# A change to a kernel

A Trainium2 kernel in raw Bass. Each change is traced through the code before it is run; then its result is given, and at the end why.

## The inputs

From the reference program:

~~~python
D_MODEL = 1024
BATCH = 1
SEQ = 256
DEPTH = 2
GRID_W = 64
CTX_LEN = 256
Q_BLOCK = 128
EPS = 1e-6
ROPE_BASE = 10000.0
N_MOD = 6
SC_WIDTH = D_MODEL // 2
SC_IN = 3 * SC_WIDTH
SC_KERNEL = 3
MLA_V = 128
MLA_NOPE = 128
MLA_ROPE = 64
MLA_HEADS = (D_MODEL - SC_WIDTH) // MLA_V
MLA_Q_RANK = 3 * D_MODEL // 8
MLA_KV_RANK = D_MODEL // 4
EVEN_IN = SC_IN + MLA_Q_RANK + MLA_KV_RANK + MLA_ROPE
MLA_SCALE = (MLA_NOPE + MLA_ROPE) ** -0.5
DIFF_WIDTH = 3 * D_MODEL // 4
DIFF_HEAD = 64
DIFF_HEADS = DIFF_WIDTH // (2 * DIFF_HEAD)
DIFF_SCALE = DIFF_HEAD ** -0.5
FNET_WIDTH = D_MODEL - DIFF_WIDTH
FNET_GROUPS = 4
FNET_GROUP_DIM = FNET_WIDTH // FNET_GROUPS
ODD_IN = 3 * DIFF_WIDTH + FNET_WIDTH
D_FF = ((8 * D_MODEL // 3 + 127) // 128) * 128
N_EXPERTS = 8
TOP_K = 2
kernel_name = 'hybrid_diffusion_conv_mla_diffattn_fnet_moe'
_drawn_inputs = setup_inputs
def setup_inputs(seed: int = 0) -> dict:
    key = jax.random.key(seed)
    ks = iter(list(jax.random.split(key, 32)))
    ne, no = (DEPTH + 1) // 2, DEPTH // 2
    D, F, E = D_MODEL, D_FF, N_EXPERTS
    def nrm(shape, std):
        return std * jax.random.normal(next(ks), shape, jnp.float32)
    def gain(shape):
        return 1.0 + nrm(shape, 0.02)
    return {
        'x': nrm((BATCH, SEQ, D), 1.0),
        'c': nrm((BATCH, D), 1.0),
        'ctx': nrm((BATCH, CTX_LEN, D), 1.0),
        'c_ctx': nrm((D,), 1.0),
        'ev_mod_w': nrm((ne, D, N_MOD * D), 0.5 * D ** -0.5),
        'ev_mod_b': nrm((ne, N_MOD * D), 0.02),
        'ev_norm_g': gain((ne, 4, D)),
        'ev_w_in': nrm((ne, D, EVEN_IN), D ** -0.5),
        'ev_conv_w': nrm((ne, SC_KERNEL, SC_WIDTH), SC_KERNEL ** -0.5),
        'ev_q_norm_g': gain((ne, MLA_Q_RANK)),
        'ev_w_uq': nrm((ne, MLA_Q_RANK, MLA_HEADS * (MLA_NOPE + MLA_ROPE)), MLA_Q_RANK ** -0.5),
        'ev_kv_norm_g': gain((ne, MLA_KV_RANK)),
        'ev_w_ukv': nrm((ne, MLA_KV_RANK, MLA_HEADS * (MLA_NOPE + MLA_V)), MLA_KV_RANK ** -0.5),
        'ev_w_out': nrm((ne, D, D), D ** -0.5),
        'ev_ffn_gate': nrm((ne, D, F), D ** -0.5),
        'ev_ffn_up': nrm((ne, D, F), D ** -0.5),
        'ev_ffn_down': nrm((ne, F, D), F ** -0.5),
        'od_mod_w': nrm((no, D, N_MOD * D), 0.5 * D ** -0.5),
        'od_mod_b': nrm((no, N_MOD * D), 0.02),
        'od_norm_g': gain((no, 4, D)),
        'od_w_in': nrm((no, D, ODD_IN), D ** -0.5),
        'od_lambda': nrm((no, 4, DIFF_HEAD), 0.1),
        'od_subln_g': gain((no, 2 * DIFF_HEAD)),
        'od_w_out': nrm((no, D, D), D ** -0.5),
        'od_router': nrm((no, D, E), D ** -0.5),
        'od_exp_gate': nrm((no, E, D, F), D ** -0.5),
        'od_exp_up': nrm((no, E, D, F), D ** -0.5),
        'od_exp_down': nrm((no, E, F, D), F ** -0.5),
    }
def setup_inputs(seed=0):
    import zlib
    import numpy as np
    out = dict(_drawn_inputs(seed))
    spreads = {}
    factors = {'ev_q_norm_g': 4.879, 'ev_kv_norm_g': 7.227, 'od_subln_g': 4.159}
    for name, (base, spread) in spreads.items():
        noise = np.random.default_rng([zlib.crc32(name.encode()), seed]).standard_normal(out[name].shape)
        drawn = base * np.exp(spread * noise) if base else spread * noise
        out[name] = __import__('jax').numpy.asarray(drawn.astype(out[name].dtype))
    for name, factor in factors.items():
        out[name] = (out[name] * factor).astype(out[name].dtype)
    return out
~~~

## The kernel

This version passes the check below. Parts that the changes do not touch are left out, as marked.

~~~python
import math
from contextlib import ExitStack
import concourse.bass as bass
import numpy as np
from concourse import mybir
ALU = mybir.AluOpType
ACT = mybir.ActivationFunctionType
AX = mybir.AxisListType
F32 = mybir.dt.float32
F32R = mybir.dt.float32r
I32 = mybir.dt.int32
P = 128
D = 1024
KD = D // P
TL = 256
T = 512
FF = 2816
NF = FF // P
NE = 8
# ... lines 20 to 27 left out
PIECE = 2048
N_MOD = 48
MOD_FIRST, MOD_WIN = 8, 18
WIN = 9
S_WOUT, S_GU, S_DOWN, S_OIN, S_OOUT, S_MOE = 57, 61, 83, 94, 104, 108
# ... lines 33 to 38 stand in the diff
OIN_COLUMNS = (0, 1, 2, 9, 3, 4, 5, 6, 7, 8)
SLOTS = 11
SPLITS = 3
def s_win(p):
    return MOD_FIRST + 3 * p
def s_mod(n):
    if n < MOD_FIRST:
        return n
    m = n - MOD_FIRST
    return MOD_FIRST + 3 * (m // 2) + 1 + m % 2 if m < MOD_WIN else MOD_FIRST + WIN + MOD_WIN + m - MOD_WIN
# ... lines 49 to 52 left out
NORM_MODS, ATT_MODS, OUT_MODS, GAP_MODS = 12, 31, 35, 40
# ... lines 54 to 72 left out
LATENT, CONTEXT, ALL = (0, TL), (TL, T), (0, T)
NORM_DIM = {N_Q: QR * P, N_KV: KVR * P}
NORM_COLS = {N_EYL: LATENT, N_E2L: LATENT, N_EYC: CONTEXT, N_E2C: CONTEXT, N_EFL: LATENT, N_EFC: CONTEXT, N_O1L: LATENT,
# ... lines 76 to 96 left out
def halves_of(n):
    lo, hi = NORM_COLS.get(n, ALL)
# ... lines 99 to 103 left out
def rinv_free(n):
    lo, hi = NORM_COLS.get(n, ALL)
# ... lines 106 to 147 left out
def build(nc, x_d, vec_d, cst_d, rope_d, dft_d, uq_d, ukv_d, w_d, out_d):
    sent = nc.dram_tensor("sent", (NE * SLOTS_OF, D), F32).ap()
    back = nc.dram_tensor("back", (NE * SLOTS_OF, D), F32).ap()
    with ExitStack() as ctx:
        def sb(name, shape, dt=F32):
            return ctx.enter_context(nc.sbuf_tensor(name, shape, dt))
        sems = {}
        def sem(name):
            if name not in sems:
# ... lines 157 to 163 stand in the diff
        al = sb("al", [P, KD, T], F32R)
        sh = sb("sh", [P, 2, T], F32R)
        sl = sb("sl", [P, 2, T], F32R)
        x = sb("x", [P, KD, T])
        cst = sb("cst", [P, 5, P])
        ident, ones, tri, iota, rot = (cst[:, i, :] for i in range(5))
        rope = sb("rope", [P, 2, TL])
        vec = sb("vec", [P, NVEC])
# ... lines 172 to 182 stand in the diff
        def area(at, *dims):
            n = int(np.prod(dims))
            v = raw[:, H0 + at:H0 + at + n]
            if len(dims) == 2:
                v = v.rearrange("p (a b) -> p a b", a=dims[0])
# ... lines 188 to 194 stand in the diff
        q_pe = area(2048, HEADS // 2, T)
        cu = area(4096, HEADS * 2, 258).rearrange("p (c s) t -> p c s t", s=2)
        k_nope = area(4096, HEADS, T)
        v_e = area(6144, 4, T)
        uq = area(8192, QR, 768)
        ukv = area(10496, KVR, 1024)
# ... lines 201 to 213 stand in the diff
        q_o = area(0, DH, TL)
        k_o = area(1536, DH, T)
        v_o = area(4608, 4, 768)
        f_o = area(7680, 2, TL)
        mid = area(8192, 4, 256)
        dftc = area(9216, 256)
        dftt = area(9472, 4, 256)
        o_o = area(10496, DH, TL)
        pr_o = area(12032, 2, 2, T)
        pt_o = area(14080, 2, T)
        shiftB = area(14336, 4, 256)
        tok = area(12288, 2, D)
# ... lines 226 to 240 left out
        def vc(name, a=0, b=None):
            o, w = VEC[name]
            return vec[:, o + a:o + (w if b is None else b)]
# ... lines 244 to 254 left out
        landed = [sem(f"landed{i}") for i in range(SLOTS)]
# ... lines 256 to 261 left out
        mod_used = sem("mod_used")
        cond_ready, modv_ready, scales_ready = map(sem, ("cond_ready", "modv_ready", "scales_ready"))
# ... lines 264 to 284 left out
        def _(sp):
            sp.dma_start(vec[:, :], vec_d).then_inc(vecs_loaded, 16)
            for p, (kind, i) in enumerate(RING):
# ... lines 288 to 305 left out
                if p >= EARLY_SLOTS:
# ... lines 307 to 309 left out
                    else:
                        sp.wait_ge(mod_used, j + 1)
# ... lines 312 to 327 left out
            def load(J, turns, first):
                with sp.Fori(0, turns) as e:
                    for r in range(PER_EXPERT):
                        sp.wait_ge(w_lo, PER_EXPERT * e + (MAIN + J + r - SLOTS + 1))
                        sp.dma_start(slot((J + r) % SLOTS),
                                     w_d[bass.ds(PER_EXPERT * e + (S_MOE + first + r), 1)].rearrange("o p n -> (o p) n")
                                     ).then_inc(landed[(J + r) % SLOTS], 16)
                for i in range(first + PER_EXPERT * turns, PIECES):
                    J_i = J - first + i
                    sp.wait_ge(w_lo, MAIN + J_i - SLOTS + 1)
                    at = i if i < PIECES - 1 else i + 2
                    sp.dma_start(slot(J_i % SLOTS), w_d[S_MOE + at]).then_inc(landed[J_i % SLOTS], 16)
# ... lines 340 to 352 left out
        def _(act):
            chain = [0]
            def link(ins):
                chain[0] += 1
                ins.then_inc(sem("act_chain"), 1)
                act.wait_ge(sem("act_chain"), chain[0])
# ... lines 359 to 386 left out
            def root(n):
# ... lines 388 to 393 left out
                act.activation(rinv[:, cols], ps[:, bank_of(n), 0:cols.stop - cols.start], ACT.Ln, bias=eps[:, 0:1],
# ... lines 395 to 397 left out
            def modulate(n, layer, which, shift, k, b):
                modv = (mod0, mod1)[layer]
                act.wait_ge(t_ready, T_AT[n, k] + 1)
                hs = halves_of(n)
                for i, c in enumerate(hs):
                    act.activation(b[:, i * TL:(i + 1) * TL], b[:, i * TL:(i + 1) * TL], ACT.Identity,
                                   bias=modv[:, shift + k, c:c + 1], scale=scl[:, layer, which, k, c:c + 1]).then_inc(mod_h, 1)
                act.wait_ge(mod_h, MOD_H_BEFORE[n] + len(hs) * (k + 1))
# ... lines 406 to 433 stand in the diff
            for p in range(WIN):
# ... lines 435 to 442 left out
                act.activation(dst[0], ps[:, bank, :], ACT.Copy)
                act.activation(dst[1], ps[:, bank + 1, :], ACT.Copy).then_inc(evac_act, 1)
            act.wait_ge(evac_act, evacs(("w", 8), "act"))
# ... lines 446 to 459 stand in the diff
                if n % 4 == 3 and n < 12:
# ... lines 461 to 464 left out
                act.activation(dst, ps[:, n % 4, :], ACT.Copy).then_inc(sem("proj_ready"), 1)
            def attention(name, units, exp, out, begun=None):
                s_ = lambda k: sem(f"{name}_{k}")
                for i in range(len(units) + 3):
# ... lines 469 to 475 left out
                    if 2 <= i <= len(units) + 1:
# ... lines 477 to 481 left out
                        pt, bank = (pt_e, 2) if name == "mla" else (pt_o, 4)
                        act.activation(pt[:, u % 2, 0:n], ps[:, bank + u % 2, 0:n], ACT.Copy).then_inc(s_("pt"), 1)
# ... lines 484 to 491 stand in the diff
                return act.activation(pr_e[:, i % 2, 0:n], ps[:, i % 2, 0:n], ACT.Exp, bias=small[:, 16 + i:17 + i],
                                      scale=MLA_SCALE, accum_out=small[:, 32 + i:33 + i])
            def out_e(u):
                h, j, _, _ = units[u]
                act.activation(ah[:, HEADS + h, j * P:(j + 1) * P], ps[:, 4 + u % 2, 0:P], ACT.Copy
                               ).then_inc(sem("mla_ohi"), 1)
            attention("mla", units, exp_e, out_e)
            def out_unit(u):
# ... lines 500 to 505 left out
                act.activation(y_e[:, 2 * p:2 * p + 2, h * TL:(h + 1) * TL], ps[:, u % 4, :].rearrange("p (a b) -> p a b", a=2),
                               ACT.Copy).then_inc(evac_act, 1)
# ... lines 508 to 510 left out
            def gu_half(u):
# ... lines 512 to 518 left out
                act.activation(tmp[u % 2][:, TL:T], ps[:, (8 + u) % 4, 0:TL], ACT.Silu).then_inc(sem("silu"), 1)
            modulate_e2 = lambda n, k: modulate(n, 0, 2, 24, k, tmp[k % 2][:, 0:TL])
            out_unit(0)
            out_unit(1)
# ... lines 523 to 532 stand in the diff
                    split(M_GU)
            out_unit(6)
            for k in range(6, KD):
                stream_square(N_E2L, k)
# ... lines 537 to 550 stand in the diff
                modulate_e2(N_E2C, k)
# ... lines 552 to 557 left out
            def hidden_hi(f):
# ... lines 559 to 564 left out
                act.activation(sh[:, f % 2, :], hid[:, f, :], ACT.Copy).then_inc(sem("hid_hi"), 1)
            for m in range(3, NF):
# ... lines 567 to 573 left out
                act.activation(tmp[m % 2], ps[:, 2 * (m % 2), :], ACT.Silu).then_inc(sem("silu"), 1)
# ... lines 575 to 592 left out
            def project(p):
                act.wait_ge(w_used, M_OIN + p + 1)
                bank = evac_banks(("i", p))[0]
                if p == OIN_F:
                    act.activation(f_o[:, :, :], ps[:, bank:bank + 2, 0:TL], ACT.Copy).then_inc(evac_act, 1)
                elif p >= OIN_V:
                    c = (p - OIN_V) * 256
                    act.activation(v_o[:, :, c:c + 256],
                                   ps[:, bank:bank + 2, :].rearrange("p b (t n) -> p (b t) n", t=2),
                                   ACT.Copy).then_inc(evac_act, 1)
                elif p >= OIN_K:
                    j = 2 * (p - OIN_K)
                    act.activation(k_o[:, j:j + 2, :], ps[:, bank:bank + 2, :], ACT.Copy).then_inc(evac_act, 1)
                else:
                    act.activation(q_o[:, 2 * p:2 * p + 2, :], ps[:, bank:bank + 2, 0:TL], ACT.Copy, scale=-DIFF_SCALE).then_inc(evac_act, 1)
            for k in range(KD):
                sub_square(k, 0)
# ... lines 610 to 616 stand in the diff
                next_square(N_O1L, k)
# ... lines 618 to 631 stand in the diff
            for k in range(4, KD):
# ... lines 633 to 645 stand in the diff
                split(M_OIN + p + 1)
                if p == 9:
                    act.wait_ge(sem("four_ps"), 1)
                    act.activation(mid[:, :, :].rearrange("p a b -> p (a b)"),
                                   ps[:, 6:8, :].rearrange("p a b -> p (a b)"), ACT.Copy).then_inc(sem("four_mid"), 1)
# ... lines 651 to 653 left out
            def last_piece():
                project(OIN - 1)
                act.wait_ge(sem("four_ps"), 2)
                act.activation(ah[:, 6:8, 0:TL], ps[:, 6, :].rearrange("p (a b) -> p a b", a=2), ACT.Copy
                               ).then_inc(sem("four_hi"), 1)
            ounits = diff_units()
            def exp_o(i):
                for m in range(2):
                    ins = act.activation(pr_o[:, i % 2, m, :], ps[:, 2 * ((i + 1) % 2) + m, :], ACT.Exp,
                                         bias=small[:, 16 + 2 * i + m:17 + 2 * i + m], scale=-1.0,
                                         accum_out=small[:, 40 + 2 * i + m:41 + 2 * i + m])
                return ins
            def out_o(u):
                h, j, _, _ = ounits[u]
                act.activation(o_o[:, h, j * P:(j + 1) * P], ps[:, 6 + u % 2, 0:P], ACT.Copy).then_inc(sem("diff_out"), 1)
# ... lines 669 to 687 left out
            for h in range(DH):
# ... lines 689 to 691 left out
                act.activation(ah[:, h, 0:TL], o_o[:, h, :], ACT.Copy).then_inc(sem("o_hi"), 1)
            def first_split(j):
                act.wait_ge(landed[j], 16 * (early_landings[j] + 1))
                act.wait_ge(w_used, MAIN - SPLITS + j + 1)
                for h in range(2):
                    act.activation(wh[:, j, half(h)], slot(j)[:, half(h)], ACT.Copy).then_inc(w_hi, 1)
            for p in range(4):
                s = M_OOUT + p
                split(s + 2)
                if p == 0:
                    act.wait_ge(sem("shift_ps"), 1)
                    act.activation(shiftB.rearrange("p a b -> p (a b)"), ps[:, 6:8, :].rearrange("p a b -> p (a b)"),
                                   ACT.Copy).then_inc(sem("shift_ready"), 1)
# ... lines 705 to 707 left out
                act.activation(y_o[:, 2 * p:2 * p + 2, :], ps[:, bank:bank + 2, 0:TL], ACT.Copy).then_inc(evac_act, 1)
# ... lines 709 to 711 left out
            for k in range(KD):
                squares(N_O2, lambda k: x[:, k, 0:TL], lambda k: act.wait_ge(res_done, 4 * KD + k + 1), chunks=(k,))
                act.activation(scaled_x[:, k, :], x[:, k, 0:TL], ACT.Copy, scale=scl[:, 1, 2, k, 0:1]).then_inc(sem("x_scaled"), 1)
            root(N_O2)
            act.wait_ge(sem("top_ready"), 1)
            for t in range(2):
                act.activation(ex[:, t, :], L[:, t, :], ACT.Exp, bias=neg_top[:, t:t + 1]).then_inc(sem("ex_ready"), 1)
# ... lines 719 to 727 left out
            def gathered(count):
                act.wait_ge(sem("xe_ps"), count)
                act.activation(xeh[:, :, :].rearrange("p a b -> p (a b)"),
                               ps[:, 6:8, :].rearrange("p a b -> p (a b)"), ACT.Copy).then_inc(sem("xe_h"), 1)
            def experts(no):
                at = Pass(no)
                def split_next(e, j):
                    J = at.J + j
                    act.wait_ge(landed[J % SLOTS], 3 * 16 * e + 16 * (early_landings[J % SLOTS] + J // SLOTS + 1))
                    act.wait_ge(w_used, PER_EXPERT * e + at.used + max(j - SPLITS + 1, 0))
                    for h in range(2):
                        act.activation(wh[:, J % SPLITS, piece_half(h)], slot(J % SLOTS)[:, piece_half(h)], ACT.Copy).then_inc(w_hi, 1)
# ... lines 740 to 744 left out
                def hidden_hi(e, g):
                    act.wait_ge(sem("hid_T"), 11 * e + (at.turned + g + 1))
                    act.activation(sh[:, g % 2, 0:256], ps[:, 5, 0:256], ACT.Copy).then_inc(sem("hT_hi"), 1)
# ... lines 748 to 780 left out
            def output(no):
# ... lines 782 to 799 left out
                act.activation(last_row[:, 1, 0:512], last_row[:, 1, 0:512], ACT.Copy, scale=out_rinv[:, 1:2]).then_inc(sem("y_norm_act"), 1)
# ... lines 801 to 807 left out
        def _(dve):
            chain = [0]
            def link(ins):
                chain[0] += 1
                ins.then_inc(sem("dve_chain"), 1)
                dve.wait_ge(sem("dve_chain"), chain[0])
            done = [0]
            def split(upto):
                while done[0] <= min(upto, MAIN - 1):
                    s = done[0]
                    for h in range(2):
                        dve.wait_ge(w_hi, 2 * s + h + 1)
                        ins = dve.tensor_tensor(wl[:, s % SPLITS, half(h)], slot(ring_slot("main", s))[:, half(h)],
                                                wh[:, s % SPLITS, half(h)].bitcast(F32), ALU.subtract)
                    ins.then_inc(w_lo, 1)
# ... lines 823 to 826 left out
            def counted(n, k, ins):
                assert T_AT[n, k] == turned[0]
                turned[0] += 1
                ins.then_inc(t_ready, 1)
# ... lines 831 to 851 left out
            def residual_add(n, layer, which, k, b):
                dve.wait_ge(t_ready, T_AT[n, k] + 1)
                for i, c in enumerate(halves_of(n)):
                    dve.scalar_tensor_tensor(
                        out=x[:, k, c * TL:(c + 1) * TL], in0=b[:, i * TL:(i + 1) * TL],
                        scalar=scl[:, layer, which, k, c:c + 1], in1=x[:, k, c * TL:(c + 1) * TL],
                        op0=ALU.mult, op1=ALU.add).then_inc(res_done, 1)
            def residual(n, src, layer, which):
                inverse(n)
                W = len(halves_of(n))
                for k in range(KD + 1):
# ... lines 863 to 866 left out
                    if k:
                        residual_add(n, layer, which, k - 1, tmp[(k - 1) % 2])
# ... lines 869 to 881 stand in the diff
                                                scalar=1.0, in1=vc(f"norm{layer}", 16 * which, 16 * which + 16),
                                                op0=ALU.add, op1=ALU.mult)
            def scale_post(layer, which, chunk):
                modv = (mod0, mod1)[layer]
                return dve.tensor_tensor(flat(scl[:, layer, which, :, :]), flat(modv[:, chunk:chunk + KD, :]),
                                         vc(f"norm{layer}", 16 * which, 16 * which + 16), ALU.mult)
            dve.memset(condP, 0.0).then_inc(sem("cond_cleared"), 1)
            dve.memset(eps[:, :], EPS).then_inc(consts_set, 1)
            link(dve.memset(flat(area(4096, HEADS * 2, 258)), 0.0))
            dve.wait_ge(vecs_loaded, 16)
# ... lines 892 to 900 stand in the diff
            link(dve.tensor_scalar(small[:, 8:9], vc("subln"), 1.0 - LAM_INIT, None, ALU.mult))
            split(0)
# ... lines 903 to 909 stand in the diff
            for k in range(KD):
                dve.wait_ge(mod_hi, k + 1)
                dve.tensor_tensor(al[:, k, :], xn[:, k, :], ah[:, k, :].bitcast(F32), ALU.subtract).then_inc(mod_lo, 1)
            def conv(c):
                t = tmp[c % 2].rearrange("p (s t) -> p s t", s=2)
                w = lambda j: vc("conv", 4 * j + c, 4 * j + c + 1)
# ... lines 916 to 960 left out
            def rotate(dst, turned, w, signal, buf, heads):
                t = tmp[buf][0:w, 0:heads * TL].rearrange("p (h t) -> p h t", h=heads)
                for h in range(heads):
                    dve.tensor_tensor(t[:, h, :], turned[:, h, :], sinb[0:w, :], ALU.mult)
                    ins = dve.tensor_tensor(dst[:, h, :], dst[:, h, :], cosb[0:w, :], ALU.mult)
                link(ins)
                dve.tensor_tensor(dst, dst, t, ALU.add).then_inc(signal, 1)
# ... lines 968 to 974 left out
            def attention(name, units, scale, scaled, out, begun=None):
# ... lines 976 to 978 left out
                for i in range(len(units) + 3):
                    if i < len(units):
# ... lines 981 to 987 left out
                        if name == "diff":
                            dve.tensor_reduce(small[:, cols], src, AX.X, ALU.min).then_inc(s_("negmax"), 1)
                        else:
                            link(dve.tensor_reduce(small[:, cols], src, AX.X, ALU.max))
                            dve.tensor_scalar(small[:, cols], small[:, cols], -scale, None, ALU.mult).then_inc(s_("negmax"), 1)
# ... lines 993 to 996 left out
                    if 1 <= i <= len(units):
# ... lines 998 to 1000 left out
                        link(dve.reciprocal(small[:, cols], small[:, cols]))
                        scaled(u).then_inc(s_("probs"), 1)
            units = mla_units()
            def scaled_e(i):
                n = units[i][2]
                return dve.tensor_scalar(pr_e[:, i % 2, 0:n], pr_e[:, i % 2, 0:n], small[:, 32 + i:33 + i], None, ALU.mult)
            def out_e(u):
                h, j, _, _ = units[u]
                cols = slice(j * P, (j + 1) * P)
                dve.wait_ge(sem("mla_ohi"), u + 1)
# ... lines 1011 to 1017 stand in the diff
            scale_post(0, 3, 40).then_inc(scales_ready, 1)
# ... lines 1019 to 1045 left out
            modulate(N_E2C, beside)
            for u in range(2, 6):
# ... lines 1048 to 1054 stand in the diff
            link(dve.tensor_tensor(lower, iota[:, None, 0:NE].broadcast_to([P, NE, NE]),
                                   iota[:, 0:NE, None].broadcast_to([P, NE, NE]), ALU.is_lt))
            weighed = vc("norm0").rearrange("p (k e) -> p k e", k=KD)
            link(dve.tensor_tensor(weighed, router, mod1[:, 24:24 + KD, 0:1].broadcast_to([P, KD, NE]), ALU.mult))
            dve.tensor_reduce(router_shift, weighed.rearrange("p k e -> p e k"), AX.X, ALU.add).then_inc(sem("router_shift"), 1)
# ... lines 1060 to 1102 left out
            dve.memset(small[:, 9:10], 0.0).then_inc(sem("y2_used"), 1)
            split(M_OIN + 3)
            def beside(k):
# ... lines 1106 to 1112 stand in the diff
            for p in range(OIN_F, OIN):
                split(M_OIN + p + 2)
# ... lines 1115 to 1117 left out
                if p == 7:
                    dve.tensor_tensor(diag, ident[:, None, :].broadcast_to([P, KD, P]),
                                      mod1[:, 24:24 + KD, 0:1].broadcast_to([P, KD, P]), ALU.mult).then_inc(sem("diag_ready"), 1)
# ... lines 1121 to 1147 left out
            def first_split(j):
                for h in range(2):
                    dve.wait_ge(w_hi, 2 * (MAIN + j) + h + 1)
                    ins = dve.tensor_tensor(wl[:, j, half(h)], slot(j)[:, half(h)], wh[:, j, half(h)].bitcast(F32), ALU.subtract)
                ins.then_inc(w_lo, 1)
# ... lines 1153 to 1185 left out
            for t in range(2):
                ins = dve.tensor_scalar(sel[:, t, :], iota, rank[:, t, 0:1], -1.0, ALU.subtract, ALU.is_equal)
            ins.then_inc(sem("sel_ready"), 1)
# ... lines 1189 to 1206 left out
            for t in range(2):
                ins = dve.tensor_scalar(back_sel[:, t, :], iota, rank[:, t, NE - 1:NE], -1.0, ALU.subtract, ALU.is_equal)
            link(ins)
            for t in range(2):
                ins = dve.tensor_scalar(back_sel[:, t, :], back_sel[:, t, :], ex[:, t, NE - 1:NE], None, ALU.mult)
            ins.then_inc(sem("back_sel"), 1)
# ... lines 1213 to 1217 left out
            dve.tensor_reduce(gate_first, ex, AX.X, ALU.add).then_inc(sem("gates_ready"), 1)
# ... lines 1219 to 1221 left out
            def sum_rows(count):
# ... lines 1223 to 1227 left out
                for t in range(2):
                    dve.wait_ge(sem("rows_summed"), summed_rows[0] + t + 1)
                    dve.scalar_tensor_tensor(out=last_row[:, t, :], in0=last_row[:, t, :], scalar=gate_last[:, t:t + 1],
                                             in1=first_row[:, t, :], op0=ALU.mult, op1=ALU.add).then_inc(sem("rows_summed"), 1)
                summed_rows[0] += 4
            def first_gathered():
                for h in range(2):
                    dve.wait_ge(sem("first_xe_h"), h + 1)
                    part = slice(4 * h, 4 * h + 4)
# ... lines 1237 to 1242 left out
            def experts(no):
                at = Pass(no)
                def split_next(e, j):
                    J = at.J + j
                    for h in range(2):
                        dve.wait_ge(w_hi, 2 * PER_EXPERT * e + (2 * (MAIN + J) + h + 1))
                        ins = dve.tensor_tensor(wl[:, J % SPLITS, piece_half(h)], slot(J % SLOTS)[:, piece_half(h)],
                                                wh[:, J % SPLITS, piece_half(h)].bitcast(F32), ALU.subtract)
                    ins.then_inc(w_lo, 1)
# ... lines 1252 to 1323 left out
        def _(pool):
# ... lines 1325 to 1333 left out
            rows = lambda c: bass.IndirectOffsetOnAxis(ap=rows_of[:, c:c + 1], axis=0)
# ... lines 1335 to 1337 left out
            for c in range(SENT):
                pool.indirect_dma_start(sent[:, :], rows(c), tok[:, c % 2, :], None).then_inc(sem("rows_moved"), 16)
# ... lines 1340 to 1366 left out
            pool.wait_ge(w_lo, MAIN + PIECES - SLOTS + 2)
# ... lines 1368 to 1379 left out
        def _(pe):
# ... lines 1381 to 1402 left out
            def out_pieces(first, W, n, ready=None):
                for p in range(4):
                    piece(first + p, W, None if p else ready)
                    if p:
# ... lines 1407 to 1427 stand in the diff
                         for b in evac_banks(e)]
# ... lines 1429 to 1470 left out
            pe.wait_ge(cond_ready, 1)
            mod_piece(0)
            mod_piece(1)
            pe.wait_ge(sem("cst_loaded"), 16)
# ... lines 1475 to 1500 stand in the diff
            for g in range(HEADS // 2):
# ... lines 1502 to 1513 left out
            for n, parts in enumerate(jobs):
# ... lines 1515 to 1517 left out
                    pe.wait_ge(t_ready, T_AT[N_KV, KVR - 1] + 1)
# ... lines 1519 to 1524 stand in the diff
            def attention(name, units, scores, pv, pr, filler, begun=0, ahead=0):
                s_ = lambda k: sem(f"{name}_{k}")
                tb, ob = (2, 4) if name == "mla" else (4, 6)
                pt = pt_e if name == "mla" else pt_o
# ... lines 1529 to 1532 left out
                for i in range(len(units) + 3):
                    if begun <= i < (2 + ahead if ahead else len(units)):
                        score(i)
                    filler(i)
# ... lines 1537 to 1557 left out
            pe.wait_ge(sem("proj_ready"), len(jobs))
# ... lines 1559 to 1566 stand in the diff
                r = slice(64 * (h % 2), 64 * (h % 2) + 64)
                return pe.matmul(ps[:, i % 2, 0:n], q_pe[r, h // 2, j * P:(j + 1) * P], k_pe[r, k0:k0 + n],
                                 start=False, stop=True)
# ... lines 1570 to 1576 stand in the diff
            stream_sum = lambda k: (lambda: sum_square(N_E2L, k))
# ... lines 1578 to 1583 left out
            for u, (p, h) in enumerate(OUT_UNITS):
# ... lines 1585 to 1587 left out
                if u == 2:
                    pe.wait_ge(scales_ready, 2)
# ... lines 1590 to 1597 stand in the diff
                sum_square(N_E2C, k - 1)
# ... lines 1599 to 1605 stand in the diff
                half_piece(M_GU + m, (8 + u) % 4, h,
# ... lines 1607 to 1629 left out
            pe.wait_ge(sem("y2_dve"), 2)
            mod_piece(GAP_MODS)
            sum_squares(N_EFC, range(2, KD))
            sum_squares(N_O1L)
            filler(GAP_MODS + 1)
            filler(GAP_MODS + 2)
            pe.wait_ge(sem("y2_dve"), 4)
            def turn(t):
                src = q_o[:, 2 * t:2 * t + 2, :] if t < 3 else k_o[:, 2 * t - 6:2 * t - 4, 0:TL]
                pe.wait_ge(evac_act, evacs(("i", t if t < 3 else t - 3 + OIN_K), "act"))
                if t >= 2:
# ... lines 1641 to 1644 left out
            def latent_chunk(k):
                pe.wait_ge(mod_lo, MOD_BEFORE[N_O1L] + k + 1)
                if k in (2, 5):
                    filler(GAP_MODS + 2 + (k + 1) // 3)
# ... lines 1649 to 1664 left out
            for p in range(OIN):
# ... lines 1666 to 1668 left out
                    sum_squares(N_O1C, range(4))
# ... lines 1670 to 1676 stand in the diff
                    pe.wait_ge(sem("router_shift"), 1)
# ... lines 1678 to 1689 left out
            for c in range(2):
                for n in range(4):
                    t, part = n // 2, n % 2
# ... lines 1693 to 1757 left out
            def experts(no):
# ... lines 1759 to 1784 left out
                def body(e, order, turn):
                    for q, (kind, g, half) in enumerate(order):
                        J = at.J + 2 + q
# ... lines 1788 to 1883 left out
    both = np.stack([np.cos(a), -np.sin(a)]) / norm
    dft[:, 256:] = both.reshape(2, 2, P, TL).transpose(2, 1, 0, 3).reshape(P, 1024)
    return cst, rope, dft
def kernel(x, c, ctx, c_ctx, ev_mod_w, ev_mod_b, ev_norm_g, ev_w_in, ev_conv_w, ev_q_norm_g, ev_w_uq,
# ... lines 1888 to 1914 left out
    at = S_WOUT
    g, u = (A(v)[0].reshape(D, NF, 1, P) for v in (ev_ffn_gate, ev_ffn_up))
    for part in (_columns(A(ev_w_out)[0]), _columns(np.concatenate([g, u], 2).reshape(D, 2 * FF)), _rows(A(ev_ffn_down)[0]),
                 _columns(A(od_w_in)[0]), _columns(A(od_w_out)[0])):
# ... lines 1919 to 1922 left out
    for e in range(NE):
        both = np.stack([gate[e].reshape(D, NF, P), up[e].reshape(D, NF, P)], 2)
        both = both.reshape(2, 4, P, 11, 512).transpose(3, 0, 2, 1, 4).reshape(11, 2, P, PIECE)
        rows = _rows(down[e])
# ... lines 1927 to 1945 left out
~~~

## The check

Each version is built for the chip and then run in the instruction-level simulator with its race detector on. The run must end, and the outputs must be finite and agree with the reference within bounds. A version can fail by a data race, a semaphore race, a deadlock, NaN or inf, wrong values, a read of memory that it has not written, or a refusal by the build. The simulator fills memory that was never written with NaN and refuses most reads of bytes that still belong to an earlier tile.

## Change 1, to the kernel above

~~~diff
--- before.py
+++ after.py
@@ -33,6 +33,7 @@
 PER_EXPERT = 33
 AHEAD = 3
 MOD_LAYER0 = 24
+JOINT = 4
 M_WOUT, M_GU, M_DOWN, M_OIN, M_OOUT, MAIN = 9, 13, 35, 46, 56, 60
 MOE_STREAM = 2 + NE * PER_EXPERT + AHEAD
 EARLY_SLOTS = 3
@@ -157,7 +158,7 @@
                 sems[name] = ctx.enter_context(nc.semaphore(name))
             return sems[name]
         ps = ctx.enter_context(nc.psum_tensor("ps", [P, 8, 512], F32))
-        raw = sb("raw", [P, SLOTS * PIECE])
+        raw = sb("raw", [P, SLOTS * PIECE + 2 * (JOINT - 1)])
         wh = sb("wh", [P, SPLITS, PIECE], F32R)
         wl = sb("wl", [P, SPLITS, PIECE], F32R)
         ah = sb("ah", [P, KD, T], F32R)
@@ -172,11 +173,11 @@
         mod0 = sb("mod0", [P, 48, 2])
         mod1 = sb("mod1", [P, 48, 2])
         scl = sb("scl", [P, 2, 4, KD, 2])
-        eps = sb("eps", [P, 1])
         rinv = sb("rinv", [P, T])
         sq = sb("sq", [P, 2, T])
         t2 = sb("t2", [P, T])
         small = sb("small", [P, 96])
+        eps = small[:, 92:93]
         ints = sb("ints", [P, 5], I32)
         rows_of, cnt = ints[:, 0:4], ints[:, 4:5]
         H0 = EARLY_SLOTS * PIECE
@@ -188,7 +189,7 @@
             if len(dims) == 3:
                 v = v.rearrange("p (a b c) -> p a b c", a=dims[0], b=dims[1])
             return v
-        t3 = area(15872, T)
+        t3 = area(15872 + 2 * (JOINT - 1), T)
         tmp = [t2[:, :], t3]
         b_gate = area(0, HEADS, T)
         q_nope = area(0, HEADS, T)
@@ -201,13 +202,16 @@
         zq = area(12544, QR, T)
         zkv = area(14080, KVR, T)
         k_pe = area(15104, T)
-        condP = area(15616, KD, 32)
+        condP = area(15616, 2 * (JOINT - 1) + KD * 32)
+        def cond_columns(k, j):
+            at = 2 * (JOINT - 1) + 32 * k - 2 * j
+            return condP[:, at:at + 32]
         pr_e = area(12544, 2, T)
         pt_e = area(13568, 2, T)
         xn = area(8192, KD, T)
         mod_row_at = [area(2048, 2, 256), area(8192, 2, 256)]
-        mod_row = lambda n: mod_row_at[0 if n < NORM_MODS else 1][:, n % 2, :]
-        pick_rows = small[:, 92:94]
+        mod_row = lambda q: mod_row_at[0 if JOINT * q < NORM_MODS else 1][:, q % 2, :]
+        pick_rows = small[:, 64:64 + 2 * JOINT]
         y_e = area(0, KD, T)
         hid = area(0, NF, T)
         y2_e = area(11264, KD, T)
@@ -406,28 +410,24 @@
                 act.activation(ah[:, k, cols_of(n)], b[:, 0:len(hs) * TL], ACT.Copy).then_inc(mod_hi, 1)
             act.wait_ge(vecs_loaded, 16)
             act.wait_ge(sem("cond_cleared"), 1)
-            act.activation(condP[:, :, 0:2], vc("cond").rearrange("p (k c) -> p k c", k=KD), ACT.Silu).then_inc(cond_ready, 1)
+            act.activation(condP[:, 2 * (JOINT - 1):].rearrange("p (k m) -> p k m", k=KD)[:, :, 0:2], vc("cond").rearrange("p (k c) -> p k c", k=KD), ACT.Silu).then_inc(cond_ready, 1)
             act.preload_act_table_set(LN_EXP)
-            def rows(n):
-                act.wait_ge(mod_used, n + 1)
-                if n >= 2:
-                    act.wait_ge(sem("mod_cols"), n - 1)
-                act.activation(mod_row(n), ps[:, 6 + n % 2, 0:256], ACT.Copy).then_inc(sem("mod_rows"), 1)
-            rows(0)
-            rows(1)
+            def rows(q):
+                act.wait_ge(mod_used, JOINT * q + JOINT)
+                if q >= 2:
+                    act.wait_ge(sem("mod_cols"), q - 1)
+                act.activation(mod_row(q), ps[:, 6 + q % 2, 0:256], ACT.Copy).then_inc(sem("mod_rows"), 1)
             act.wait_ge(sem("lam_sums"), 1)
             act.activation(small[:, 2:4], ps[:, 5, 0:2], ACT.Exp).then_inc(sem("lam_exp"), 1)
-            rows(2)
             act.wait_ge(x_loaded, 16)
             for k in range(KD):
                 square(N_E1, k, x[:, k, :])
-                if k % 2 and k > 1:
-                    rows(2 + k // 2)
+                if k == 5:
+                    rows(0)
             act.wait_ge(consts_set, 1)
             split(0)
             root(N_E1)
-            for n in range(MOD_FIRST - 2, MOD_FIRST):
-                rows(n)
+            rows(1)
             act.wait_ge(scales_ready, 1)
             for k in range(KD):
                 modulate(N_E1, 0, 0, 0, k, xn[:, k, :])
@@ -446,14 +446,11 @@
             squares(N_Q, lambda k: zq[:, k, :], chunks=range(QR))
             squares(N_KV, lambda k: zkv[:, k, :], chunks=range(KVR))
             root(N_Q)
-            rows(MOD_FIRST)
-            rows(MOD_FIRST + 1)
             for c in range(HEADS):
                 act.wait_ge(sem("conv_ready"), c + 1)
                 act.activation(ah[:, c, :], b_gate[:, c, :], ACT.Copy).then_inc(sem("conv_hi"), 1)
             root(N_KV)
-            for n in range(MOD_FIRST + 2, NORM_MODS):
-                rows(n)
+            rows(2)
             dsts = ([q_nope[:, h, :] for h in range(HEADS)] + [q_pe[:, g, :] for g in range(HEADS // 2)]
                     + [k_nope[:, h, :] for h in range(HEADS)] + [v_e[:, t, :] for t in range(4)])
             for n, dst in enumerate(dsts):
@@ -484,8 +481,8 @@
                     if i >= 3:
                         act.wait_ge(s_("pv"), i - 2)
                         out(i - 3)
-                    if name == "mla":
-                        rows(NORM_MODS + i)
+                    if name == "mla" and (NORM_MODS + i) % JOINT == JOINT - 1:
+                        rows((NORM_MODS + i) // JOINT)
             units = mla_units()
             def exp_e(i):
                 n = units[i][2]
@@ -523,10 +520,10 @@
             split(M_WOUT + 3)
             for u in range(2, 5):
                 out_unit(u)
-                rows(ATT_MODS + u - 2)
+                if u == 3:
+                    rows(7)
             root(N_EYL)
             out_unit(5)
-            rows(OUT_MODS - 1)
             for k in range(6):
                 stream_square(N_E2L, k)
                 if k == 3:
@@ -537,14 +534,13 @@
             root(N_E2L)
             split(M_GU + 1)
             out_unit(7)
-            rows(OUT_MODS)
+            rows(8)
             root(N_EYC)
-            rows(OUT_MODS + 1)
             for k in range(KD):
                 modulate_e2(N_E2L, k)
                 stream_square(N_E2C, k)
-                if k in (0, 2, 4):
-                    rows(OUT_MODS + 2 + k // 2)
+                if k == 4:
+                    rows(9)
             split(M_GU + 2)
             root(N_E2C)
             for k in range(KD):
@@ -610,7 +606,6 @@
             sub_square(0, 1)
             sub_square(1, 1)
             root(N_EFL)
-            rows(GAP_MODS)
             for k in range(2, KD):
                 sub_square(k, 1)
             for k in range(KD):
@@ -618,14 +613,12 @@
                 if k == 5:
                     root(N_EFC)
             root(N_O1L)
-            rows(GAP_MODS + 1)
             for k in range(KD):
                 modulate(N_O1L, 1, 0, 0, k, tmp[k % 2])
-                if k in (0, 4, 7):
-                    rows(GAP_MODS + 2 + (k + 1) // 4)
+                if k == 4:
+                    rows(10)
             split(M_OIN + 2)
             project(0)
-            rows(GAP_MODS + 5)
             for k in range(4):
                 next_square(N_O1C, k)
             split(M_OIN + 3)
@@ -633,13 +626,12 @@
                 next_square(N_O1C, k)
                 if k == 5:
                     project(1)
-                    rows(GAP_MODS + 6)
             root(N_O1C)
             for k in range(KD):
                 modulate(N_O1C, 1, 0, 0, k, tmp[k % 2])
                 if k == 3:
                     project(2)
-                    rows(N_MOD - 1)
+                    rows(11)
                     split(M_OIN + 4)
             project(OIN_F)
             for p in range(OIN_K, OIN):
@@ -869,13 +861,13 @@
             def flat(v):
                 return v.rearrange("p a b -> p (a b)")
             def take_modulation(layer, lo, hi):
-                modv = (mod0, mod1)[layer][:, 2 * lo:2 * hi, :].rearrange("p (i a c) s -> p i a c s", a=2, c=2)
-                bias = vc(f"mod_b{layer}", 4 * lo, 4 * hi).rearrange("p (i a c s) -> p i a c s", a=2, c=2, s=2)
+                split_quads = lambda v: v.rearrange("p (i a m) -> p i a m", a=2, m=4 * JOINT)
+                modv = split_quads((mod0, mod1)[layer][:, 2 * lo:2 * hi, :].rearrange("p n s -> p (n s)"))
+                bias = split_quads(vc(f"mod_b{layer}", 4 * lo, 4 * hi))
                 c0 = 256 + 48 * layer + 2 * lo
                 for a in range(2):
-                    part = ps[:, 6 + a, c0:c0 + 2 * (hi - lo)].rearrange("p (i c s) -> p i c s", c=2, s=2)
-                    ins = dve.tensor_tensor(modv[:, :, a, :, :], part, bias[:, :, a, :, :], ALU.add)
-                    link(ins)
+                    part = ps[:, 6 + a, c0:c0 + 2 * (hi - lo)].rearrange("p (i m) -> p i m", m=4 * JOINT)
+                    link(dve.tensor_tensor(modv[:, :, a, :], part, bias[:, :, a, :], ALU.add))
             def scale_pre(layer, which, chunk):
                 modv = (mod0, mod1)[layer]
                 return dve.scalar_tensor_tensor(out=flat(scl[:, layer, which, :, :]), in0=flat(modv[:, chunk:chunk + KD, :]),
@@ -892,9 +884,9 @@
             lam = vc("lam").rearrange("p (a b) -> p a b", b=2)
             dve.tensor_tensor(small[0:64, 0:2], lam[0:64, :, 0], lam[0:64, :, 1], ALU.mult).then_inc(sem("lam_prod"), 1)
             dve.wait_ge(sem("cst_loaded"), 16)
-            link(dve.tensor_tensor(pick_rows, ident[:, 0:2], ident[:, 32:34], ALU.add))
-            link(dve.tensor_tensor(pick_rows, pick_rows, ident[:, 64:66], ALU.add))
-            dve.tensor_tensor(pick_rows, pick_rows, ident[:, 96:98], ALU.add).then_inc(sem("pick_ready"), 1)
+            link(dve.tensor_tensor(pick_rows, ident[:, 0:2 * JOINT], ident[:, 32:32 + 2 * JOINT], ALU.add))
+            link(dve.tensor_tensor(pick_rows, pick_rows, ident[:, 64:64 + 2 * JOINT], ALU.add))
+            dve.tensor_tensor(pick_rows, pick_rows, ident[:, 96:96 + 2 * JOINT], ALU.add).then_inc(sem("pick_ready"), 1)
             dve.wait_ge(sem("lam_exp"), 1)
             link(dve.tensor_tensor(small[:, 6:7], small[:, 3:4], small[:, 2:3], ALU.subtract))
             link(dve.tensor_scalar(small[:, 7:8], small[:, 6:7], -LAM_INIT, None, ALU.add))
@@ -903,7 +895,7 @@
             inverse(N_E1)
             for k in range(KD):
                 if k == 5:
-                    dve.wait_ge(sem("mod_cols"), MOD_FIRST)
+                    dve.wait_ge(sem("mod_cols"), MOD_FIRST // JOINT)
                     take_modulation(0, 0, MOD_FIRST)
                     scale_pre(0, 0, 8).then_inc(scales_ready, 1)
                 normed(N_E1, x[:, k, :], xn[:, k, :], k)
@@ -1011,7 +1003,8 @@
                 dve.tensor_tensor(al[:, HEADS + h, cols], ps[:, 4 + u % 2, 0:P], ah[:, HEADS + h, cols].bitcast(F32),
                                   ALU.subtract).then_inc(sem("mla_out"), 1)
             attention("mla", units, MLA_SCALE, scaled_e, out_e)
-            dve.wait_ge(sem("mod_cols"), ATT_MODS)
+            dve.wait_ge(sem("mod_cols"), ATT_MODS // JOINT)
+            dve.wait_ge(mod_used, ATT_MODS)
             take_modulation(0, MOD_FIRST, MOD_LAYER0)
             link(scale_post(0, 1, 16))
             link(scale_pre(0, 2, 32))
@@ -1048,7 +1041,7 @@
                 gu_half(u)
                 if u >= 3:
                     split(M_GU + u)
-            dve.wait_ge(sem("mod_cols"), GAP_MODS)
+            dve.wait_ge(sem("mod_cols"), GAP_MODS // JOINT)
             take_modulation(1, 0, GAP_MODS - MOD_LAYER0)
             link(scale_pre(1, 0, 8))
             link(scale_post(1, 1, 16))
@@ -1106,7 +1099,7 @@
                 if k == 4:
                     split(M_OIN + 4)
             modulate(N_O1C, beside)
-            dve.wait_ge(sem("mod_cols"), N_MOD)
+            dve.wait_ge(sem("mod_cols"), N_MOD // JOINT)
             take_modulation(1, GAP_MODS - MOD_LAYER0, N_MOD - MOD_LAYER0)
             link(scale_pre(1, 2, 32))
             scale_post(1, 3, 40).then_inc(sem("last_scales"), 1)
@@ -1407,21 +1400,22 @@
                         sum_squares(n, (2 * p - 2, 2 * p - 1))
                 sum_squares(n, (6, 7))
             def mod_piece(n):
+                q, j = divmod(n, JOINT)
                 pe.wait_ge(*ring_landed("mod", n))
-                if n >= 2:
-                    pe.wait_ge(sem("mod_rows"), n - 1)
+                if j == 0 and q >= 2:
+                    pe.wait_ge(sem("mod_rows"), q - 1)
                 w = slot(ring_slot("mod", n))
                 for k in range(KD):
-                    j = 32 * (k % 4)
-                    mm = pe.matmul(ps[j:j + 32, 6 + n % 2, 0:256], condP[:, k, :], w[:, k * 256:(k + 1) * 256],
-                                   start=(k < 4), stop=(k >= 4))
+                    at = 32 * (k % 4)
+                    mm = pe.matmul(ps[at:at + 32, 6 + q % 2, 0:256], cond_columns(k, j), w[:, k * 256:(k + 1) * 256],
+                                   start=(j == 0 and k < 4), stop=(j == JOINT - 1 and k >= 4))
                 mm.then_inc(mod_used, 1)
-            def mod_cols(n):
-                pe.wait_ge(sem("mod_rows"), n + 1)
+            def mod_cols(q):
+                pe.wait_ge(sem("mod_rows"), q + 1)
+                at = 256 + 48 * (JOINT * q // MOD_LAYER0) + 4 * JOINT * (q % (MOD_LAYER0 // JOINT) // 2)
+                out = ps[:, 6 + q % 2, at:at + 4 * JOINT].rearrange("p (j c s) -> p j c s", c=2, s=2)
                 for c in range(2):
-                    at = 256 + 48 * (n // MOD_LAYER0) + 4 * (n % MOD_LAYER0 // 2) + 2 * c
-                    mm = pe.matmul(ps[:, 6 + n % 2, at:at + 2], mod_row(n)[:, c * P:(c + 1) * P], pick_rows,
-                                   start=True, stop=True)
+                    mm = pe.matmul(out[:, :, c, :], mod_row(q)[:, c * P:(c + 1) * P], pick_rows, start=True, stop=True)
                 mm.then_inc(sem("mod_cols"), 1)
             def claim(e):
                 older = [max([v for v in EVACS[:EVAC_AT[e]] if b in evac_banks(v)], key=EVAC_AT.get, default=None)
@@ -1475,26 +1469,24 @@
             pe.wait_ge(sem("lam_prod"), 1)
             pe.matmul(ps[:, 5, 0:2], ones[0:64, :], small[0:64, 0:2], start=True, stop=True).then_inc(sem("lam_sums"), 1)
             pe.wait_ge(sem("pick_ready"), 1)
-            mod_cols(0)
             def filler(n):
                 mod_piece(n)
-                mod_cols(n - 1)
+                if n % JOINT == 1 and n > JOINT:
+                    mod_cols(n // JOINT - 1)
             filler(2)
             for n in range(3, MOD_FIRST):
                 if n < 7:
                     sum_squares(N_E1, (2 * n - 6, 2 * n - 5))
                 filler(n)
-            mod_cols(MOD_FIRST - 1)
+            mod_cols(1)
             for p in range(WIN):
                 piece(p, T, (lambda k: pe.wait_ge(mod_lo, k + 1)) if p == 0 else None)
             sum_squares(N_Q, range(QR))
             mod_piece(MOD_FIRST)
             mod_piece(MOD_FIRST + 1)
-            mod_cols(MOD_FIRST)
             sum_squares(N_KV, range(KVR))
             for n in range(MOD_FIRST + 2, NORM_MODS):
-                filler(n)
-            mod_cols(NORM_MODS - 1)
+                mod_piece(n)
             jobs = []
             for h in range(HEADS):
                 jobs.append([(uq[:, k, h * P:(h + 1) * P], zq[:, k, :]) for k in range(QR)])
@@ -1519,6 +1511,8 @@
                 for k, (l, r) in enumerate(parts):
                     mm = pe.matmul(ps[:, n % 4, :], l, r, start=(k == 0), stop=(k == len(parts) - 1))
                 mm.then_inc(sem("proj_ps"), 1)
+                if n == 1:
+                    mod_cols(2)
                 if n == 9:
                     pe.wait_ge(root_ready, ROOT_AT[N_KV] + 1)
                     pe.matmul(ps[:, 4, :], rot, q_pe[:, :, 0:TL], start=True, stop=True).then_inc(sem("rope_ps"), 1)
@@ -1559,8 +1553,8 @@
             pe.wait_ge(sem("rope_done"), 2)
             def unit_filler(i):
                 mod_piece(NORM_MODS + i)
-                if i:
-                    mod_cols(NORM_MODS + i - 1)
+                if i > 1 and (NORM_MODS + i) % JOINT == 1:
+                    mod_cols((NORM_MODS + i) // JOINT - 1)
             def scores_e(i):
                 h, j, n, k0 = units[i]
                 pe.matmul(ps[:, i % 2, 0:n], q_nope[:, h, j * P:(j + 1) * P], k_nope[:, h, k0:k0 + n], start=True, stop=False)
@@ -1570,7 +1564,6 @@
             attention("mla", units, scores_e,
                       lambda u, b: v_e[:, units[u][3] // P + b, units[u][0] * P:(units[u][0] + 1) * P],
                       lambda u, b: pr_e[:, u % 2, b * P:(b + 1) * P], unit_filler)
-            mod_cols(ATT_MODS - 1)
             pe.wait_ge(sem("mla_out"), len(units))
             pe.wait_ge(sem("mla_pt"), len(units))
             unit_sum = lambda u: (lambda: sum_square(EY[OUT_UNITS[u][1]], OUT_UNITS[u][0], 2))
@@ -1590,8 +1583,8 @@
                     mod_piece(ATT_MODS)
                 if 3 <= u <= 5:
                     filler(ATT_MODS + u - 2)
-            filler(OUT_MODS)
-            filler(OUT_MODS + 1)
+            mod_piece(OUT_MODS)
+            mod_piece(OUT_MODS + 1)
             unit_sum(7)()
             filler(OUT_MODS + 2)
             def context_sum(k):
@@ -1599,7 +1592,7 @@
                 if k in (1, 3):
                     filler(OUT_MODS + 3 + k // 2)
                 if k == 6:
-                    mod_cols(GAP_MODS - 1)
+                    mod_cols(9)
             for u, (m, h) in enumerate(GU_UNITS):
                 pe.wait_ge(w_lo, M_GU + m + 1)
                 claim(("gu", u))
@@ -1670,7 +1663,7 @@
                 if p < 3:
                     filler(GAP_MODS + 5 + p)
                 if p == 3:
-                    mod_cols(N_MOD - 1)
+                    mod_cols(11)
                 if OIN_F <= p < OIN_F + 6:
                     turn(p - OIN_F)
                 if p == 4:
~~~

### Trace

1. Hunks in order.
- `JOINT = 4`.
- `raw` grows by 6 columns.
- `eps` becomes `small[:, 92:93]`.
- `t3` starts at 15878.
- `condP` becomes a 262-wide flat area with `cond_columns`.
- `mod_row(q)` and `pick_rows = small[:, 64:72]`.
- ACT `rows(q)` runs once per four pieces (PSUM banks 6 and 7, semaphores `mod_used`, `mod_cols`, `mod_rows`).
- `take_modulation` regroups columns; `pick_rows` is built 8 wide.
- DVE waits on `mod_cols` are divided by four, and one adds `mod_used`.
- PE `mod_piece`, `mod_cols`, `filler`, `unit_filler` and the explicit `mod_cols` calls are regrouped.

2. Space. `condP` covers area columns 15616 to 15878. `t3` covers 15878 to 16390. H0 is 3*2048 = 6144, and 6144 + 16390 = 22534 = 11*2048 + 6, the exact width of `raw`. `k_pe` ends at 15616. The growth is 24 bytes less the 4 of `eps`.

3. `cond_columns(k, j)` starts at 6 + 32k - 2j. For k=0, j=3 that is 0; for k=7, j=3 it is 224 to 256. The live pair of block k sits at 6 + 32k, so it lands on output rows 2j and 2j+1, and the rest of the window is memset zero. The Silu writes `condP[:, 6:]` as 8 blocks of 32, columns 0:2, which matches.

4. Does the longer accumulation group survive? Only j=0, k<4 has `start`; each lands in its own quadrant, and later matmuls add. The Trainium skill on PSUM says a first matmul clears the written bits of the whole bank in its quadrants, so a `mod_cols` in the same bank during an open group would break it. At n=5, group 1 is open in bank 7 and `mod_cols(0)` writes bank 6. At n=17, group 4 is in bank 6 and `mod_cols(3)` writes bank 7. `mod_cols(2)` comes after job 1, with no group open. Parity protects the groups.

5. Selection and layout. `pick_rows[p, m]` is 1 when p%32 == m for m<8, so all four quadrants are summed. `out[:, :, c, :]` is 4 by 2 against 8 moving columns, and the existing rope matmul likewise mixes a flat output with a two-dim moving operand of equal count. For q=10, `at` = 256 + 48 + 16*(4//2) = 336. `take_modulation(1, 16, 24)` uses c0 = 256 + 48 + 32 = 336, width 16 in each bank. For q=2, `at` = 272 = 256 + 2*8. The (i, a, m) split gives chunk 2*(8i + 4a + j) + c. Correct.

6. Is `small[:, 64:72]` free? MLA statistics reach column 47, and diff statistics reach 40 + 2*11 + 1 = 63. Any use of 64 to 91 in the omitted lines, or a later use of 92, cannot be read here.

7. Early phase. PE n=5 does sums (4,5), piece 5, then `mod_cols(0)`, needing `mod_rows` 1. ACT does `rows(0)` after square 5 and needs `mod_used` 4, already met. `rows(1)` needs 8, met by piece 7, which waits for nothing later on ACT. PE `mod_cols(1)` makes the count 2, and DVE waits for 8//4 = 2. No cycle. `mod_cols(2)` reads 2048 to 2304; ACT writes `q_pe` there only after job 4, which completes later on PE.

8. MLA phase. ACT takes rows 3, 4, 5, 6 at i = 3, 7, 11, 15. PE issues `mod_cols` 3, 4, 5, 6 at i = 5, 9, 13, 17. The count becomes 7 = 31//4. The extra `dve.wait_ge(mod_used, ATT_MODS)` also puts piece 30 before the PSUM read, and piece 31 waits for `scales_ready` 2. No bank overlap.

9. Output and gate phase. u=4 runs `filler(33)`: `mod_cols(7)`, count 8, after `rows(7)` at ACT u=3. `filler(37)`: `mod_cols(8)`, count 9, after `rows(8)`. `context_sum(6)` runs explicit `mod_cols(9)`, count 10, after `rows(9)`. DVE waits for 40//4 = 10 before `take_modulation(1, 0, 16)`. This use is right.

10. Gap phase, lines the diff leaves alone: `mod_piece(GAP_MODS)`, then `filler(GAP_MODS + 1)`. The new filler says `if n % JOINT == 1 and n > JOINT: mod_cols(n // JOINT - 1)`. For n=41, 41 % 4 is 1 and 41//4 - 1 is 9. So `mod_cols(9)` is issued a second time. Its wait `mod_rows >= 10` is already met, and its increment makes `mod_cols` 11 where only ten groups are turned.

11. Does the duplicate itself do damage? It reads `mod_row(9)` at area 8448 to 8704, by now covered by `hid[:, 16, :]` (8192 to 8704), so it computes meaningless finite numbers. They land in bank 7 columns 320 to 336, already consumed by DVE. The last take starts at 336, so the data does no harm. The count remains one too high.

12. Following the count: `filler(42)` has remainder 2. Pieces 43 and 44 come in `latent_chunk`, remainders 3 and 0. At p=0, `filler(45)` issues `mod_cols(10)`, count 12. Pieces 46 and 47 issue none. At p=3, `mod_cols(11)` makes 13.

13. The consumer is `dve.wait_ge(sem("mod_cols"), N_MOD // JOINT)`, value 12. It is now met by `mod_cols(10)` at p=0, not by `mod_cols(11)`. `take_modulation(1, 16, 24)` then reads `ps[:, 7, 336:352]`, which `mod_cols(11)` writes.

14. Could something else order that read? DVE first runs `modulate(N_O1C, beside)`. Its later chunks depend on ACT, which passes `rows(11)` after chunk 3. That shows `mod_rows` reached 12 and piece 47 is done; `project(2)` shows `w_used` M_OIN+3. Both increments precede `mod_cols(11)` in PE order. `split(M_OIN + 4)` needs only `w_used` M_OIN+2. No printed wait reaches DVE from a PE increment after `mod_cols(11)`. DVE's `modulate` is left out, so a hidden wait cannot be wholly excluded.

15. Consequence: PE writes bank 7 while DVE may read the same columns, an unordered write and read, and by the PSUM page a possible collision of one bank and quadrant. Values could also be stale. The semaphore has a single in-order incrementer, so it is not a semaphore race; every wait is reached, so no hang.

16. Weighing: the layout, the windows and the slots hold. The surplus increment from `filler(41)` is certain, and it leaves the last modulation read unguarded against `mod_cols(11)`. A race detector should meet this before any comparison of values. The forecast is a data race on PSUM bank 7; wrong values come second.

Verdict before the run: it fails with a data race (chance of passing: 9 in 100).

### Result

The version failed with a data race.

~~~text
PsumBankConflict: PSUM bank conflict (core 0): DVE READ(ps) and the earlier PE WRITE(ps) both use PSUM bank 7, partitions 0-31, and nothing orders them: the earlier instruction is PE instruction #3388 and engine DVE is only synchronized with PE instructions through #3338.
Prior Instruction I-9754 :  PE Matmult out=[dt.float32@ps_set+3922:[[4096, 128], [4, 4], [1, 2]]] in=[dt.float32@small_set+64:[[96, 128], [1, 8]], dt.float32@raw_set+14720:[[22534, 128], [1, 128]]] start_tensor_calc=True stop_tensor_calc=True tile_size=(128, 128) tile_position=(0, 0)  update:S[mod_cols]++1
Current Instruction I-4286 : DVE TensorTensor wait:S[dve_chain]>=65 out=[dt.float32@mod1_set+80:[[96, 128], [1, 16]]] in=[dt.float32@ps_set+3920:[[4096, 128], [1, 16]], dt.float32@vec_set+192:[[422, 128], [1, 16]]] op=AluOpType.add  update:S[dve_chain]++1
~~~

## Trying a fix

Steps 10 to 13 found this fault. The PE write at `ps_set+3922` is `mod_cols(11)`, PE #3388. The DVE read at `ps_set+3920`, bank 7 column 336, is the last `take_modulation`, synchronized only through #3338. The second `mod_cols(9)`, from `filler(GAP_MODS + 1)`, needs removing.

~~~diff
--- before.py
+++ after.py
@@ -1625,5 +1625,5 @@
             sum_squares(N_EFC, range(2, KD))
             sum_squares(N_O1L)
-            filler(GAP_MODS + 1)
+            mod_piece(GAP_MODS + 1)
             filler(GAP_MODS + 2)
             pe.wait_ge(sem("y2_dve"), 4)
~~~

Piece 41 still runs, but each group is now turned once, so `mod_cols` reaches 12 only with `mod_cols(11)` and DVE's last wait orders the bank 7 read. The other printed fillers with remainder 1 (5, 17, 21, 25, 29, 33, 37, 45) repeat no explicit call. `rows(11)` needs count 10, already reached by the remaining `mod_cols(9)`, so no deadlock is expected. Later use of `small` columns 64 to 71 or 92 in left-out lines remains the main risk. Chance of passing: 88 in 100.

The patched version passed the check.

The run confirms that calling `mod_piece` for piece 41 removes the reported race and that no further fault shows; the patched version was not run on a chip. The patch cures the fault and gives up no part of the change: piece 41 still runs, and each group is turned once. No other printed call needs mending. The forecast's remark on later use of `small` rested on left-out lines; the pass shows only that the simulator met no clash.

## Why change 1 failed

The rule that decides is the code's own count: a wait for at least a count guards the last group only if the increments that come before that group's own cannot reach the count. Before the change each piece owed one `mod_cols`, so the call for piece 41 turned piece 40 and the total ended at 48, the number of pieces.

The Trainium skill's PSUM page adds that a PE write and a VectorE read of one bank and quadrant at once raise `PSUM_COLLISION`, so a chip is exposed too, by that or by stale modulation values; not run.

The trace in hindsight. The forecast before the run was right, for the right cause; steps 10, 12 and 13 decided it. Step 14's reading that no wait orders the DVE read after `mod_cols(11)` rested partly on left-out lines of DVE's `modulate`; the message confirms it. Step 6 left open whether `small[:, 64:72]` and column 92 are free; the patched version keeps both and passes, which settles it for the simulator only. Step 11's harmless duplicate data was not tested separately, because the repair removes it.

To carry over. When a helper that signals once per item is changed to signal once per group, list every call of it, unchanged ones included, with its index, and check that the consumer's count cannot be reached before every group it needs has been signalled.
